# A change to a kernel

A Trainium2 kernel in raw Bass. Each change is traced through the code before it is run; then its result is given, and at the end why.

## The inputs

From the reference program:

~~~python
D_MODEL = 1024
BATCH = 1
SEQ = 256
DEPTH = 1
FOX_HEADS = 8
FOX_HEAD_DIM = 128
FOX_WIDTH = FOX_HEADS * FOX_HEAD_DIM
FOX_BLOCK = 128
GDN_HEADS = 8
GDN_HEAD_K = 128
GDN_HEAD_V = 128
GDN_K_WIDTH = GDN_HEADS * GDN_HEAD_K
GDN_V_WIDTH = GDN_HEADS * GDN_HEAD_V
GDN_CONV = 4
GDN_CONV_CH = 2 * GDN_K_WIDTH + GDN_V_WIDTH
GDN_CHUNK = 64
D_FF = 2816
FFN_CONV = 3
EPS = 1e-6
IN_SIZES = (FOX_WIDTH, FOX_WIDTH, FOX_WIDTH, FOX_HEADS,
            GDN_K_WIDTH, GDN_K_WIDTH, GDN_V_WIDTH, GDN_HEADS, GDN_HEADS, GDN_V_WIDTH,
            D_MODEL, D_MODEL)
D_IN = sum(IN_SIZES)
DEPTH_2 = 4
N_MIXERS = 3
D_FF_2 = 4 * D_MODEL
RMS_EPS = 1e-6
Q_BLOCK = 128
N_BUCKETS = 32
MAX_DISTANCE = 128
N_BIAS_HEADS = 16
A_HEADS = 16
A_HEAD_DIM = 64
IDX_HEADS = 8
IDX_DIM = 64
TOPK_MAX = 256
A_IN = A_HEADS * A_HEAD_DIM + 2 * A_HEAD_DIM + IDX_HEADS * IDX_DIM + IDX_DIM + IDX_HEADS
B_HEADS = 16
B_KV_HEADS = 4
B_HEAD_DIM = 64
WINDOW = 128
C_HEADS = 16
C_Q_RANK = 256
C_KV_RANK = 128
def setup_inputs(seed=0):
    out = dict(first_inputs(seed))
    for name, value in second_inputs(seed + 1).items():
        if name != "x":
            out[name + "_2"] = value
    return out
def setup_inputs(seed=0):
    import zlib
    import numpy as np
    out = dict(_drawn_inputs(seed))
    spreads = {}
    factors = {'a_q_gain_2': 8.0,
     'a_k_gain_2': 8.0,
     'b_q_gain_2': 8.0,
     'b_k_gain_2': 8.0,
     'c_q_a_gain_2': 8.0,
     'c_kv_a_gain_2': 7.903,
     'c_q_gain_2': 8.0,
     'c_k_gain_2': 8.0}
    for name, (base, spread) in spreads.items():
        noise = np.random.default_rng([zlib.crc32(name.encode()), seed]).standard_normal(out[name].shape)
        drawn = base * np.exp(spread * noise) if base else spread * noise
        out[name] = __import__('jax').numpy.asarray(drawn.astype(out[name].dtype))
    for name, factor in factors.items():
        out[name] = (out[name] * factor).astype(out[name].dtype)
    return out
~~~

## The kernel

This version passes the check below. Parts that the changes do not touch are left out, as marked.

~~~python
from contextlib import ExitStack
import numpy as np
import concourse.bass as bass
from concourse import mybir
P = 128
F32 = mybir.dt.float32
F32R = mybir.dt.float32r
I32 = mybir.dt.int32
ALU = mybir.AluOpType
ACT = mybir.ActivationFunctionType
AX = mybir.AxisListType.X
S = 256
NT = S // P
D = 1024
KD = D // P
EPS = 1e-6
RAW, SPL = 8, 4
CHUNK = 1024
COLS = 512
# ... lines 20 to 26 left out
BUCKETS, MAX_DIST = 32, 128
# ... lines 28 to 31 left out
    half = BUCKETS // 2
# ... lines 33 to 44 left out
def build(nc, x, norm_mix, w_in, fox_f_bias, gdn_conv_w, gdn_a_log, gdn_dt_bias, gdn_norm,
# ... lines 46 to 52 left out
    with ctx:
# ... lines 54 to 58 left out
        def sem(name):
            if name not in sems:
                sems[name] = ctx.enter_context(nc.semaphore("s_" + name))
            return sems[name]
# ... lines 63 to 65 left out
        wh = sb("wh", [P, SPL, CHUNK], F32R)
        wl = sb("wl", [P, SPL, CHUNK], F32R)
        X = sb("X", [P, NT, D])
        hTh = sb("hTh", [P, KD, S], F32R)
        hTl = sb("hTl", [P, KD, S], F32R)
        uTh = sb("uTh", [P, 4, S], F32R)
        uTl = sb("uTl", [P, 4, S], F32R)
        hid = sb("hid", [P, NT * COLS])
# ... lines 74 to 86 left out
        mhalf = sb("mhalf", [P, 64])
        lg_t = sb("lg", [P, 6, LGW])
        pts_t = sb("pts", [P, 4, 3 * P])
        def slot(n, width=SLOT, off=0):
            return A[:, n * SLOT + off:n * SLOT + off + width]
        UP = psum("UP", [P, 2 * COLS])
        AC = psum("AC", [P, 4 * COLS])
        TP = psum("TP", [P, 2 * COLS])
        def up(t, w=COLS):
            return UP[:, t * COLS:t * COLS + w]
        def acc(n, w=COLS, off=0):
            return AC[:, n * COLS + off:n * COLS + off + w]
# ... lines 99 to 103 left out
        def small(n):
            small_top[0] += n
            assert small_top[0] <= SMALL
            return sm[:, small_top[0] - n:small_top[0]]
        bias_table = nc.dram_tensor("bias_table", [AH, 3 * P], F32).ap()
        row_src = []
        def gain_rows(view, n, half=False):
            first = sum(r[1] for r in row_src)
# ... lines 112 to 148 left out
        items = []
# ... lines 150 to 158 left out
        def two_blocks(view, c0, k_tiles=KD):
            return [add_block(column_block(view, k_tiles, c0 + j * COLS, COLS)) for j in range(2)]
        def add_ffn(f):
# ... lines 162 to 181 left out
            tail = dn_chunks(n - 1)
# ... lines 183 to 196 left out
        it_ffn = [add_ffn(0)]
        layer_blocks = []
        for layer in range(layers):
# ... lines 200 to 237 left out
        split_done = sem("split_done")
        spl_free = sem("spl_free")
# ... lines 240 to 243 left out
        T_STAGES = []
# ... lines 245 to 249 left out
        O_GDN, G_FOX, G_GDN, Y_SUM = 4, 3, 5, 2
# ... lines 251 to 253 left out
        t_ffn = [add_t(Xv, g_ffn)]
        t_mix = []
        for layer in range(layers):
# ... lines 257 to 260 left out
        for layer in range(layers):
# ... lines 262 to 264 left out
        stage_of = {it: n for n, it in first_item.items()}
        whole = (t_in1,)
        rms_order = [t_in1, t_ffn[0], "final"] + [n for n in normed if n > t_ffn[0]]
        t_ready = sem("t_ready")
        t_done = sem("t_done")
        t_high = sem("t_high")
        t_split = sem("t_split")
        ss_done = sem("ss_done")
# ... lines 273 to 282 stand in the diff
        conv_step = sem("conv_step")
        gate_done = sem("gate_done")
        prod_done = sem("prod_done")
        fm_blocks = blk_gqkv + blk_fqk
# ... lines 287 to 295 left out
        def a_core():
            def half(h):
# ... lines 298 to 304 left out
        def b_core():
            def half(h):
# ... lines 307 to 336 left out
        LT = (slice(0, P), slice(P + 1, 3 * P + 1))
# ... lines 338 to 394 left out
        def small_loads(sp):
# ... lines 396 to 401 left out
            for dst, src in ((rc_bias[:, 0:8], fox_f_bias[0]), (rc_bias[:, 8:16], gdn_dt_bias[0]),
                             (rc_alog, gdn_a_log[0]), (rc_gdn, gdn_norm[0]), (rc_cq, c_q_gain_2[0]),
                             (rc_ck, c_k_gain_2[0]), (rc_sink, b_sinks_2[0])):
                sp.dma_start(dst, src.partition_broadcast(P)).then_inc(sem("rowc_in"), 16)
            sp.dma_start(posi[:, :], positions_2[0].rearrange("(t p) -> p t", p=P), allow_slow_non_contiguous=True)\
              .then_inc(sem("rowc_in"), 16)
        def ready(engine, n, half=1):
            if n == t_in1:
                engine.wait_ge(sem("x_in"), 16)
            elif n == t_gdn:
                engine.wait_ge(t_ready, 1)
            elif n == t_y:
                engine.wait_ge(t_ready, 2 + half)
            elif n in t_mix:
                engine.wait_ge(t_ready, 4 + 2 * t_mix.index(n) + half)
# ... lines 417 to 422 left out
        def item_chunks(it):
            kind, c0 = items[it][0:2]
            return range(c0, c0 + (len(items[it][2]) if kind == "block" else 4))
        def accumulated(engine, it):
            kind, c0 = items[it][0:2]
            engine.wait_ge(spl_free, c0 + (len(items[it][2]) if kind == "block" else 8 * items[it][3]))
        def rms_index(n):
            return rms_order.index(n)
        def delta_rule_act(act, A_, link, read_gate):
# ... lines 432 to 434 left out
            A_(ge[:, :, 16:24], gx[:, :, 16:24], ACT.Exp, scale=-1.0).then_inc(sem("g_exp"), 1)
# ... lines 436 to 927 left out
        def latent_pe(pe, M, transposes, b, block_mm):
# ... lines 929 to 939 left out
            for n in range(16):
# ... lines 941 to 944 left out
                dst = AC if n % 2 == 0 else TP
# ... lines 946 to 950 left out
        def _(sp):
            sp.dma_start(Xv, x[0].rearrange("(t p) d -> p t d", p=P)).then_inc(sem("x_in"), 16)
            def load(c, j=None, it=0):
                if c >= RAW:
                    sp.wait_ge(split_done, c - RAW + 1 + (8 * it if j is not None else 0))
                for off, w, src in chunks[c].pieces:
                    dst = raw_view(c)[:, :, off:off + w]
                    sp.dma_start(dst, src).then_inc(raw_in(c), 16)
            def ffn_load(c, f, up_, k, it):
# ... lines 960 to 965 left out
                elif f == 0:
                    kk, b = divmod(k, 2)
                    wd = w_down[0].rearrange("(i k p) n -> p i k n", p=P, k=2)
                    sp.dma_start(raw_view(c), wd[:, bass.ds(it, 1), kk, b * COLS:(b + 1) * COLS]).then_inc(raw_in(c), 16)
# ... lines 970 to 972 left out
                else:
                    kk, b = divmod(k, 2)
# ... lines 975 to 977 left out
            first = True
            for item in items:
                if item[0] == "block":
                    for c in range(item[1], item[1] + len(item[2])):
                        load(c)
                    if first:
                        first = False
                        small_loads(sp)
                        at = 0
                        for view, n, half in row_src[1:]:
                            for h in range(2 if half else 1):
                                dst = stage1[at:at + n, 64 * h:64 * h + 64] if half else stage1[at:at + n, :]
                                sp.dma_start(dst, view).then_inc(sem("rows_in"), 16)
                            at += n
                else:
                    _, c0, f, n = item
# ... lines 994 to 1003 left out
            for cb in range(2):
                upto(sp, "t_ready", 4 + 2 * layers + cb)
                cols = slice(cb * COLS, (cb + 1) * COLS)
                sp.dma_start(rows_out[:, :, cols], X[:, :, cols]).then_inc(sem("out_done"), 16)
            sp.wait_ge(sem("out_done"), 32)
        @block.scalar
        def _(act):
            A_ = act.activation
            chain = [0]
            def link(ins):
                chain[0] += 1
                ins.then_inc(sem("act_chain"), 1)
                act.wait_ge(sem("act_chain"), chain[0])
            def high(c, it=None):
                if it is None:
                    act.wait_ge(raw_in(c), arrive[c])
                    if c >= SPL:
                        act.wait_ge(spl_free, c - SPL + 1)
                else:
                    act.wait_ge(raw_in(c), it * per_iteration(arrive, c) + arrive[c])
                    act.wait_ge(spl_free, it * 8 + (c - SPL + 1))
                A_(wh[:, c % SPL, 0:size(c)], raw[:, c % RAW, 0:size(c)], ACT.Copy).then_inc(high_done, 1)
# ... lines 1026 to 1039 left out
            def read_block(it, dst, w, scale=None, func=ACT.Copy, square=None):
# ... lines 1041 to 1045 left out
                if square:
                    for t in range(NT):
                        to, src = square(t)
# ... lines 1049 to 1054 left out
            def sum_squares(n):
                if T_STAGES[n][1] is None:
                    return
                ready(act, n)
                square_rows(rms_index(n))
            def square_rows(q):
# ... lines 1061 to 1064 left out
                last.then_inc(ss_done, 1)
            def scaled(n):
                if T_STAGES[n][1] is not None:
                    act.wait_ge(r_done, rms_index(n) + 1)
            def high_half(n, half):
                gain = T_STAGES[n][1]
                act.wait_ge(t_done, 2 * n + half + 1)
                for quarter in range(2):
                    k0 = 4 * half + 2 * quarter
                    if gain is None:
                        last = A_(hTh[:, k0:k0 + 2, :], tpb(quarter).rearrange("p (k s) -> p k s", s=S), ACT.Copy)
                    else:
                        for k in range(2):
                            last = A_(hTh[:, k0 + k, :], tpb(quarter, S, k * S), ACT.Copy,
                                      scale=gains[:, gain + k0 + k:gain + k0 + k + 1])
                    last.then_inc(t_high, 1)
            def fox_core():
                for i in range(H1 // 2 + 3):
                    if i < H1 // 2:
                        for h in (2 * i, 2 * i + 1):
                            act.wait_ge(m_done, h + 1)
                            for t in range(NT):
                                cols = lg_t[:, h % 6, LT[t]]
# ... lines 1088 to 1091 left out
                    if 2 <= i < H1 // 2 + 2:
                        for h in (2 * i - 4, 2 * i - 3):
# ... lines 1094 to 1096 left out
                            A_(pts_t[:, h % 4, :], tpb(h % 2, 3 * P), ACT.Copy).then_inc(pe_done, 1)
                    if i >= 3:
                        for h in (2 * i - 6, 2 * i - 5):
                            act.wait_ge(pv_done, h + 1)
                            A_(hTh[:, h, :], acc(h % 2, S), ACT.Copy).then_inc(fh_done, 1)
            def att_core(n):
                hb, pb = AH * n, PAIRS * n
                seg = LTS if att_list[n].get("sink") else LT
                for i in range(PAIRS + 3):
                    if i < PAIRS:
                        for h in (2 * i, 2 * i + 1):
                            act.wait_ge(max_done, hb + h + 1)
                            for t in range(NT):
                                cols = lg_t[:, h % 6, seg[t]]
# ... lines 1111 to 1114 left out
                    if 2 <= i < PAIRS + 2:
                        if i >= 4:
                            act.wait_ge(ov_done, pb + i - 3)
                        for h in (2 * i - 4, 2 * i - 3):
                            act.wait_ge(tr_done, hb + h + 1)
                            A_(pts_t[:, h % 4, :], tpb(h % 2, 3 * P), ACT.Copy).then_inc(ev_done, 1)
                    if i >= 3:
                        act.wait_ge(ov_done, pb + i - 2)
                        A_(hTh[:, i - 3, :], acc((i - 3) % 2, S), ACT.Copy).then_inc(oh_done, 1)
# ... lines 1124 to 1134 stand in the diff
                        high(c0 + 4)
                        high_half(stage_of[it], 1)
                        sum_squares(stage_of[it])
                        high(c0 + 5)
                        high(c0 + 6)
                        scaled(stage_of[it])
                        act.wait_ge(spl_free, c0 + 4)
                        hidden_rows(lambda t: acc(2 + t))
                        high(c0 + 7)
                    else:
                        act.wait_ge(spl_free, used)
                        hidden_rows(up)
                        if nxt:
# ... lines 1148 to 1162 stand in the diff
                        else:
                            high(dn + k)
                body(0, None, True)
# ... lines 1166 to 1171 stand in the diff
            high_half(t_in1, 0)
            def feature_block(m):
                if m >= 2:
                    act.wait_ge(ft_done, m - 1)
                read_block(fm_blocks[m], lambda t: tk(m)[:, t, :], COLS, r_tok)
            def silu(m):
                act.wait_ge(fm_done, m + 1)
                part = slot(m // 2, 1024, (m % 2) * 1024)
                A_(part, part, ACT.Silu).then_inc(silu_done, 1)
# ... lines 1181 to 1211 left out
            act.wait_ge(t_ready, 5)
            square_rows(2)
            for layer in range(layers):
# ... lines 1215 to 1217 left out
                else:
# ... lines 1219 to 1226 left out
                    if kind == 0:
                        for h in range(8):
# ... lines 1229 to 1231 left out
                            A_(LG[:, h % 2, :], up(h % 2, 3 * P), ACT.Relu, scale=0.125)\
                                .then_inc(sem("ir_done"), 1)
                    gq = g_aq + lb if kind == 0 else g_bq
                    for half in range(2):
                        upto(act, "qt_done", 2 * SI[layer] + half + 1)
                        src = TP[:, :] if half == 0 else AC[:, 2 * COLS:4 * COLS]
                        A_(slot(4, 1024, 1024 * half), src, ACT.Copy, scale=gains[:, gq:gq + 1])\
                            .then_inc(sem("qc_done"), 1)
# ... lines 1240 to 1246 stand in the diff
            chain = [0]
            def link(ins):
                chain[0] += 1
                ins.then_inc(sem("pool_chain"), 1)
                pool.wait_ge(sem("pool_chain"), chain[0])
# ... lines 1252 to 1279 left out
                link(pool.memset(view, 1.0))
                select(view, -w, [[-2 * w, n], [0, w]], 1, 0.0)
                select(view, 2 * w - 1, [[2 * w, n], [0, w]], -1, 0.0)
            pool.nop().then_inc(sem("const_done"), 1)
            def rms(q):
# ... lines 1285 to 1290 stand in the diff
                link(pool.tensor_tensor(ss, ss, mhalf[:, 0:NT], ALU.pow))
                pool.tensor_tensor(r_tok, r_tok, ss, ALU.mult).then_inc(r_done, 1)
            rms(0)
            pool.wait_ge(sem("rel_built"), 1)
            pool.dma_start(bias_table, stage_bt).then_inc(sem("bias_out"), 16)
            upto(pool, "nr_in", 1)
            pool.tensor_tensor(nr, nr, mhalf[:, 0:32], ALU.pow).then_inc(sem("nr_done"), 1)
# ... lines 1298 to 1324 left out
            pool.tensor_tensor(oss, oss, mhalf[:, 0:16], ALU.pow).then_inc(sem("ro_done"), 1)
            pool.wait_ge(t_ready, 1)
# ... lines 1327 to 1337 left out
            pool.wait_ge(t_split, 4 * t_y + 4)
            pool.wait_ge(sem("bias_out"), 16)
            load_bias(0)
            pool.dma_start(slot(2, D), norm_final.partition_broadcast(P)).then_inc(sem("nf_in"), 16)
# ... lines 1342 to 1344 left out
            for layer in range(layers):
# ... lines 1346 to 1350 left out
                if kind == 2:
# ... lines 1352 to 1354 left out
                    pool.tensor_tensor(lat_ss, lat_ss, mhalf[:, 0:4], ALU.pow).then_inc(sem("lr_done"), 1)
                    for n in range(2):
                        upto(pool, "h3_in", n + 1)
                        pool.tensor_tensor(hss[:, 32 * n:32 * n + 32], hss[:, 32 * n:32 * n + 32], mhalf[:, 0:32],
                                           ALU.pow).then_inc(sem("h3_done"), 1)
                else:
# ... lines 1361 to 1372 left out
                    for h in range(AH):
# ... lines 1374 to 1379 left out
                                pool.tensor_copy(lg_t[:, h % 6, c:c + 1], nsink[:, h:h + 1])
                        pool.tensor_tensor(BM[:, h % 2, 0:P], BIAS[:, h, P:S], mask[:, 0:P], ALU.add)
                        pool.tensor_tensor(BM[:, h % 2, P:3 * P], BIAS[:, h, :], mask[:, P:3 * P], ALU.add)\
                            .then_inc(bm_done, 1)
# ... lines 1384 to 1394 stand in the diff
            chain = [0]
            def link(ins):
                chain[0] += 1
                ins.then_inc(sem("dve_chain"), 1)
                dve.wait_ge(sem("dve_chain"), chain[0])
            def rest(c, it=None):
                dve.wait_ge(high_done, c + 1 if it is None else it * 8 + (c + 1))
                n = size(c)
                V.tensor_tensor(wl[:, c % SPL, 0:n], raw[:, c % RAW, 0:n], wh[:, c % SPL, 0:n].bitcast(F32),
                                ALU.subtract).then_inc(split_done, 1)
            def ahead(it, between=None):
                if it < len(items):
                    cs_ = list(item_chunks(it))
                    for i, c in enumerate(cs_):
                        rest(c)
# ... lines 1410 to 1416 stand in the diff
                            between()
                        if i == 0 and it - 1 in stage_of and items[it - 1][0] == "block":
                            low_half(stage_of[it - 1], 1)
                            if it - 1 == after_final:
                                final_norm()
            def final_norm():
                dve.wait_ge(r_done, 3)
                upto(dve, "nf_in", 16)
                for half in range(2):
                    cols = slice(half * COLS, (half + 1) * COLS)
# ... lines 1427 to 1430 left out
            def low_half(n, half):
                gain = T_STAGES[n][1]
                for quarter in range(2):
                    k0 = 4 * half + 2 * quarter
                    dve.wait_ge(t_high, 4 * n + 2 * half + quarter + 1)
                    if gain is None:
                        last = V.tensor_tensor(hTl[:, k0:k0 + 2, :], tpb(quarter).rearrange("p (k s) -> p k s", s=S),
                                               hTh[:, k0:k0 + 2, :].bitcast(F32), ALU.subtract)
                    else:
                        for k in range(2):
                            last = V.scalar_tensor_tensor(hTl[:, k0 + k, :], tpb(quarter, S, k * S),
                                                          gains[:, gain + k0 + k:gain + k0 + k + 1],
                                                          hTh[:, k0 + k, :].bitcast(F32), ALU.mult, ALU.subtract)
                    last.then_inc(t_split, 1)
            def fox_core():
                for i in range(H1 // 2 + 3):
# ... lines 1447 to 1467 left out
                    if i >= 3:
                        for h in (2 * i - 6, 2 * i - 5):
                            dve.wait_ge(fh_done, h + 1)
                            V.tensor_tensor(hTl[:, h, :], acc(h % 2, S), hTh[:, h, :].bitcast(F32),
                                            ALU.subtract).then_inc(o_done, 1)
            def att_core(n):
# ... lines 1474 to 1476 left out
                for i in range(PAIRS + 3):
# ... lines 1478 to 1502 left out
                    if i >= 3:
                        dve.wait_ge(oh_done, pb + i - 2)
                        V.tensor_tensor(hTl[:, i - 3, :], acc((i - 3) % 2, S), hTh[:, i - 3, :].bitcast(F32),
                                        ALU.subtract).then_inc(ol_done, 1)
            def ffn(f, it):
                n, b = it_n[f], it_base[f]
                c0 = items[it][1]
                cv = slot(0, 1024).rearrange("p (k s) -> p k s", s=S)
                fc = fconvw[:, :, :]
                def conv(j, static):
                    def w(tap, k):
                        tile = (k // 2) * 22 + k % 2
                        if static is None:
                            return fc[:, tap, bass.ds(j * 2 + tile, 1)]
                        return fc[:, tap, 2 * static + tile:2 * static + tile + 1]
                    dve.wait_ge(ut_done, j + (b + 1))
                    for tap in (2, 1, 0):
                        d = 2 - tap
                        for k in range(4):
                            src = TP[:, k * S:(k + 1) * S - d]
                            if tap == 2:
                                last = V.tensor_scalar(cv[:, k, :], src, w(tap, k), None, ALU.mult)
                            else:
                                last = V.scalar_tensor_tensor(cv[:, k, d:S], src, w(tap, k), cv[:, k, d:S],
                                                              ALU.mult, ALU.add)
                        last.then_inc(conv_step, 1)
                        dve.wait_ge(conv_step, j * 3 + (3 * b + 3 - tap))
                def body(j, nxt, begin=False):
                    if nxt:
                        for k in range(4):
# ... lines 1533 to 1550 stand in the diff
                        else:
                            rest(c0 + 8 * (n - 1) + 4 + k)
                body(0, True, True)
# ... lines 1554 to 1563 stand in the diff
                    g = gid(it)
                    accumulated(dve, it)
                    for t in range(NT):
                        v = X[:, t, j * COLS:(j + 1) * COLS]
                        last = V.tensor_tensor(v, v, bank(g, t), ALU.add)
                    last.then_inc(blk_free(g), 1)
                for j, it in enumerate(blocks):
                    ahead(it + 1, lambda: add(j, it))
            upto(dve, "gt_done", 1)
            V.tensor_copy(gains[:, 0:KD], up(0, KD)).then_inc(sem("gains_done"), 1)
# ... lines 1574 to 1576 left out
            def conv4(m):
                dve.wait_ge(ft_done, m + 1)
                dst = slot(m // 2, 1024, (m % 2) * 1024).rearrange("p (k s) -> p k s", s=S)
                for tap in (3, 2, 1, 0):
                    d = 3 - tap
                    for k in range(4):
                        w = convw[:, tap * 24 + 4 * m + k:tap * 24 + 4 * m + k + 1]
                        src = TP[:, k * S:(k + 1) * S - d]
# ... lines 1585 to 1645 left out
            last.then_inc(t_ready, 1)
# ... lines 1647 to 1656 left out
            for n, (blocks, gate, gated) in enumerate(((blk_bf, G_FOX, blk_gf), (blk_bg, G_GDN, blk_gg))):
                for j, it in enumerate(blocks):
# ... lines 1659 to 1662 left out
                    for t in range(NT):
                        cols = slice(j * COLS, (j + 1) * COLS)
                        dst = tok(Y_SUM)[:, t, cols] if n == 0 else tok(gate)[:, t, cols]
                        last = V.tensor_tensor(dst, tok(gate)[:, t, cols], bank(g, t), ALU.mult)
                    last.then_inc(blk_free(g), 1)
                    if n == 1:
                        evacuated(dve, it)
                        V.tensor_tensor(tok(Y_SUM)[:, :, cols], tok(Y_SUM)[:, :, cols], tok(gate)[:, :, cols],
                                        ALU.add).then_inc(t_ready, 1)
            upto(dve, "x_again", 16)
            residual_blocks(blk_wo)
# ... lines 1674 to 1680 stand in the diff
                if kind == 2:
                    latent_dve(dve, V, link, b, ahead)
                else:
# ... lines 1684 to 1693 stand in the diff
        @block.tensor
        def _(pe):
            M = pe.matmul
            second_half = [None]
            att_wait = [None]
            def use(c, it, outs, lh, ll, k0, first, last):
                pe.wait_ge(split_done, c + 1 if it is None else it * 8 + (c + 1 - 8))
                ch = chunks[c]
                w_hi = wh[:, c % SPL, 0:size(c)].rearrange("p (k n) -> p k n", k=ch.nk)
                w_lo = wl[:, c % SPL, 0:size(c)].rearrange("p (k n) -> p k n", k=ch.nk)
                for k in range(ch.nk):
                    if second_half[0] is not None and lh is hTh and (k0 + k) % 2 == 0:
                        pe.wait_ge(t_split, second_half[0] + (k0 + k) // 2 + 1)
                        if k0 + k == KD - 2:
                            second_half[0] = None
                    if att_wait[0] is not None:
                        pe.wait_ge(att_wait[0][0], att_wait[0][1] + k0 + k + 1)
                        if k0 + k == KD - 1:
                            att_wait[0] = None
                    for t in range(NT):
                        a_hi = lh[:, k0 + k, t * P:(t + 1) * P]
                        a_lo = ll[:, k0 + k, t * P:(t + 1) * P]
# ... lines 1716 to 1721 stand in the diff
                if n is not None:
                    if n in whole:
                        stage_half(n, 0)
                        if n == t_in1:
                            upto(pe, "mix_in", 16)
                            transposes([(up(0, KD), stage0[0:KD, :])], sem("gt_done"))
                            upto(pe, "gains_done", 1)
                    hidden(n)
                _, c0, cs_, g = items[it]
                if g >= 2:
                    pe.wait_ge(blk_free(g), g // 2)
                k0 = k_first
# ... lines 1734 to 1741 left out
            def transposes(pairs, signal):
# ... lines 1743 to 1745 left out
                last.then_inc(signal, 1)
            def stage_half(n, half):
                src = T_STAGES[n][0]
                ready(pe, n, half)
                if half == 1:
                    pe.wait_ge(t_split, 4 * n + 2)
                transposes([(TP[:, k * S + t * P:k * S + (t + 1) * P],
                             src[:, t, (4 * half + k) * P:(4 * half + k + 1) * P])
                            for k in range(4) for t in range(NT)], t_done)
            def hidden(n):
                second_half[0] = 4 * n
            def fox_core():
                for i in range(H1 // 2 + 3):
                    if i < H1 // 2:
                        for h in (2 * i, 2 * i + 1):
                            if h >= 2:
                                pe.wait_ge(m_done, h - 1)
                            dst = acc(2 + h % 2, 3 * P)
# ... lines 1764 to 1789 left out
            def att_core(n):
                c = att_list[n]
                hb, pb = AH * n, PAIRS * n
                for i in range(PAIRS + 3):
# ... lines 1794 to 1807 left out
                    if i >= 3:
# ... lines 1809 to 1812 left out
                        dst = lambda h: AC[64 * (h % 2):64 * (h % 2) + 64, (p % 2) * COLS:(p % 2) * COLS + S]
# ... lines 1814 to 1819 left out
            def ffn(f, it):
                n, b = it_n[f], it_base[f]
                c0 = items[it][1]
                ups = [up(t) for t in range(NT)]
                def up_mm(c, j, outs=ups, mid=None, at=None):
                    for k in range(4):
                        use(c + k, j, outs, hTh, hTl, 2 * k, k == 0, k == 3)
                        if k == at:
                            mid()
# ... lines 1829 to 1845 stand in the diff
                hidden(stage_of[it])
                up_mm(c0, None, [acc(2 + t) for t in range(NT)], lambda: stage_half(stage_of[it], 1), 0)
                up_mm(c0 + 4, None, ups, lambda: transpose_hidden(0), 1)
                pe.wait_ge(ul_done, b + 1)
                dn_mm(c0 + 8, None, True, False)
                transpose_hidden(1)
                with pe.Fori(2, n) as j:
                    up_mm(c0 + 4, j)
                    pe.wait_ge(ul_done, j + b)
                    dn_mm(c0 + 8, j, False, False)
# ... lines 1856 to 1861 stand in the diff
                if m >= 1:
                    pe.wait_ge(fm_done, m)
                transposes([(TP[:, k * S + t * P:k * S + (t + 1) * P], tk(m)[:, t, k * P:(k + 1) * P])
                            for k in range(4) for t in range(NT)], ft_done)
            for m in range(6):
# ... lines 1867 to 1872 left out
                if m == 2:
                    upto(pe, "rows_in", 16 * sum(2 if half else 1 for _, _, half in row_src[1:]))
                    evacuated(pe, fm_blocks[1])
                    transposes([(acc(0, n_gain_rows - KD), stage1[0:n_gain_rows - KD, :])], sem("gt_done"))
# ... lines 1877 to 1903 left out
            for layer in range(layers):
                b, kind = layer_blocks[layer], layer % 3
                if kind == 2:
                    latent_pe(pe, M, transposes, b, block_mm)
                else:
                    short_pe(pe, M, transposes, b, block_mm, layer)
                att_core(layer)
                if gid(b["out"][0]) % 2:
# ... lines 1912 to 1918 stand in the diff
        "a_w_in_2", "a_q_gain_2", "a_k_gain_2", "a_w_out_2",
        "b_w_in_2", "b_q_gain_2", "b_k_gain_2", "b_sinks_2", "b_w_out_2",
        "c_w_in_2", "c_q_a_gain_2", "c_w_q_b_2", "c_kv_a_gain_2", "c_w_kv_b_2", "c_q_gain_2", "c_k_gain_2",
        "c_w_out_2"]
# ... lines 1923 to 1935 left out
~~~

## The check

Each version is built for the chip and then run in the instruction-level simulator with its race detector on. The run must end, and the outputs must be finite and agree with the reference within bounds. A version can fail by a data race, a semaphore race, a deadlock, NaN or inf, wrong values, a read of memory that it has not written, or a refusal by the build. The simulator fills memory that was never written with NaN and refuses most reads of bytes that still belong to an earlier tile.

## Change 1, to the kernel above

~~~diff
--- before.py
+++ after.py
@@ -273,10 +273,12 @@
         r_done = sem("r_done")
         ss = small(2)
         r_tok = small(2)
+        r_sq = small(2)
         it_n = [items[i][3] for i in it_ffn]
         it_base = [sum(it_n[:f]) for f in range(layers + 1)]
+        u_base = [2 * b - it_n[0] if b else 0 for b in it_base]
         hid_done = sem("hid_done")
-        sq_done = sem("sq_done")
+        relu_done = sem("relu_done")
         ut_done = sem("ut_done")
         uh_done = sem("uh_done")
         ul_done = sem("ul_done")
@@ -1124,11 +1126,9 @@
             def ffn(f, it):
                 n, b = it_n[f], it_base[f]
                 c0 = items[it][1]
-                squared = f > 0
                 def hidden_rows(src):
                     for t in range(NT):
-                        last = A_(hid[:, t * COLS:(t + 1) * COLS], src(t), ACT.Relu if squared else ACT.Copy,
-                                  scale=r_tok[:, t:t + 1])
+                        last = A_(hid[:, t * COLS:(t + 1) * COLS], src(t), ACT.Copy, scale=r_tok[:, t:t + 1])
                     last.then_inc(hid_done, 1)
                 def body(j, used, nxt):
                     if used is None:
@@ -1148,15 +1148,11 @@
                             for k in range(4):
                                 high(c0 + 4 + k, j)
                     dn = c0 + 8 if nxt else c0 + 8 * (n - 1) + 4
-                    if squared:
-                        act.wait_ge(ut_done, j + (b + 1))
-                        A_(uTh[:, :, :], TP[:, :].rearrange("p (k s) -> p k s", s=S), ACT.Copy).then_inc(uh_done, 1)
-                    else:
-                        act.wait_ge(conv_step, j * 3 + 3 * (b + 1))
-                        A_(slot(0, 512), slot(0, 512), ACT.Silu).then_inc(gate_done, 1)
-                        act.wait_ge(prod_done, j + (b + 1))
-                        A_(uTh[:, 0:2, :], slot(1, 512).rearrange("p (k s) -> p k s", s=S), ACT.Copy)\
-                            .then_inc(uh_done, 1)
+                    act.wait_ge(conv_step, j * 3 + 3 * (b + 1))
+                    A_(slot(0, 512), slot(0, 512), ACT.Silu).then_inc(gate_done, 1)
+                    act.wait_ge(prod_done, j + (b + 1))
+                    A_(uTh[:, 0:2, :], slot(1, 512).rearrange("p (k s) -> p k s", s=S), ACT.Copy)\
+                        .then_inc(uh_done, 1)
                     for k in range(4):
                         if nxt:
                             high(dn + k, j)
@@ -1166,6 +1162,49 @@
                 with act.Fori(1, n - 1) as j:
                     body(j, j * 8 + c0, True)
                 body(n - 1, c0 + 8 * (n - 1), False)
+            def ffn_squared(f, it):
+                n, b = it_n[f], it_base[f]
+                c0 = items[it][1]
+                def u_high(j, half):
+                    act.wait_ge(hid_done, j + (b + 1))
+                    A_(uTh[:, 2 * half:2 * half + 2, :],
+                       hid[:, half * COLS:(half + 1) * COLS].rearrange("p (k s) -> p k s", s=S), ACT.Copy)\
+                        .then_inc(uh_done, 1)
+                def relu(src):
+                    A_(hid[:, :], src, ACT.Relu).then_inc(relu_done, 1)
+                high(c0 + 4)
+                high_half(stage_of[it], 1)
+                sum_squares(stage_of[it])
+                high(c0 + 5)
+                high(c0 + 6)
+                act.wait_ge(ss_done, rms_index(stage_of[it]) + 1)
+                act.wait_ge(spl_free, c0 + 4)
+                relu(AC[:, 2 * COLS:4 * COLS])
+                high(c0 + 7)
+                u_high(0, 0)
+                u_high(0, 1)
+                for k in range(4):
+                    high(c0 + 8 + k)
+                with act.Fori(1, n - 1) as j:
+                    act.wait_ge(spl_free, j * 8 + c0)
+                    relu(UP[:, :])
+                    for half in range(2):
+                        high(c0 + 4 + 2 * half, j)
+                        high(c0 + 5 + 2 * half, j)
+                        u_high(j, half)
+                    for k in range(4):
+                        high(c0 + 8 + k, j)
+                tail = c0 + 8 * (n - 1) + 4
+                act.wait_ge(spl_free, tail - 4)
+                relu(UP[:, :])
+                high(tail)
+                high(tail + 1)
+                act.wait_ge(spl_free, tail - 2)
+                u_high(n - 1, 0)
+                high(tail + 2)
+                act.wait_ge(spl_free, tail)
+                u_high(n - 1, 1)
+                high(tail + 3)
             act.dma_start(stage0[0:KD, :], row_src[0][0]).then_inc(sem("mix_in"), 16)
             ahead(0)
             upto(act, "gains_done", 1)
@@ -1240,7 +1279,7 @@
                 att_core(layer)
                 for it in b["out"]:
                     ahead(it + 1)
-                ffn(layer + 1, it_ffn[layer + 1])
+                ffn_squared(layer + 1, it_ffn[layer + 1])
                 ahead(it_ffn[layer + 1] + 1)
         @block.gpsimd
         def _(pool):
@@ -1285,6 +1324,11 @@
                 pool.wait_ge(ss_done, q + 1)
                 link(pool.tensor_scalar(r_tok, ss, 1.0 / D, EPS, ALU.mult, ALU.add))
                 pool.tensor_tensor(r_tok, r_tok, mhalf[:, 0:NT], ALU.pow).then_inc(r_done, 1)
+            def rms_squared(q):
+                pool.wait_ge(ss_done, q + 1)
+                link(pool.tensor_scalar(r_sq, ss, 1.0 / D, EPS, ALU.mult, ALU.add))
+                link(pool.tensor_tensor(r_sq, r_sq, mhalf[:, 0:NT], ALU.pow))
+                pool.tensor_tensor(r_sq, r_sq, r_sq, ALU.mult).then_inc(r_done, 1)
             def rms_after_final(q):
                 pool.wait_ge(ss_done, q + 1)
                 link(pool.tensor_scalar(ss, ss, 1.0 / D, EPS, ALU.mult, ALU.add))
@@ -1384,11 +1428,7 @@
                 if layer == 2:
                     pool.wait_ge(ov_done, 3 * PAIRS)
                     load_bias(1)
-                rms(rms_index(t_ffn[layer + 1]))
-                b0, n = it_base[layer + 1], it_n[layer + 1]
-                with pool.Fori(0, n) as j:
-                    pool.wait_ge(hid_done, j + (b0 + 1))
-                    pool.tensor_tensor(hid[:, :], hid[:, :], hid[:, :], ALU.mult).then_inc(sq_done, 1)
+                rms_squared(rms_index(t_ffn[layer + 1]))
         @block.vector
         def _(dve):
             V = dve
@@ -1410,7 +1450,7 @@
                         if i == 0 and it in stage_of and stage_of[it] in t_mix:
                             f = items[it - 1]
                             dve.wait_ge(spl_free, f[1] + 8 * f[3] - 2)
-                            add_to_x(t_ready, 0)
+                            add_to_x(t_ready, 0, f[2])
                         if i == min(1, len(cs_) - 1) and it in stage_of and stage_of[it] not in whole:
                             low_half(stage_of[it], 0)
                         if i == len(cs_) - 2 and between is not None:
@@ -1533,18 +1573,13 @@
                             rest(c0 + 4 + k, j)
                             if begin and k == 0:
                                 low_half(stage_of[it], 1)
-                    if f > 0:
-                        dve.wait_ge(uh_done, j + (b + 1))
-                        V.tensor_tensor(uTl[:, :, :], TP[:, :].rearrange("p (k s) -> p k s", s=S),
-                                        uTh[:, :, :].bitcast(F32), ALU.subtract).then_inc(ul_done, 1)
-                    else:
-                        conv(j, None if nxt else n - 1)
-                        dve.wait_ge(gate_done, j + (b + 1))
-                        V.tensor_tensor(slot(1, 512), slot(0, 512), slot(0, 512, 512), ALU.mult).then_inc(prod_done, 1)
-                        dve.wait_ge(prod_done, j + (b + 1))
-                        dve.wait_ge(uh_done, j + (b + 1))
-                        V.tensor_tensor(uTl[:, 0:2, :], slot(1, 512).rearrange("p (k s) -> p k s", s=S),
-                                        uTh[:, 0:2, :].bitcast(F32), ALU.subtract).then_inc(ul_done, 1)
+                    conv(j, None if nxt else n - 1)
+                    dve.wait_ge(gate_done, j + (b + 1))
+                    V.tensor_tensor(slot(1, 512), slot(0, 512), slot(0, 512, 512), ALU.mult).then_inc(prod_done, 1)
+                    dve.wait_ge(prod_done, j + (b + 1))
+                    dve.wait_ge(uh_done, j + (b + 1))
+                    V.tensor_tensor(uTl[:, 0:2, :], slot(1, 512).rearrange("p (k s) -> p k s", s=S),
+                                    uTh[:, 0:2, :].bitcast(F32), ALU.subtract).then_inc(ul_done, 1)
                     for k in range(4):
                         if nxt:
                             rest(c0 + 8 + k, j)
@@ -1554,10 +1589,52 @@
                 with dve.Fori(1, n - 1) as j:
                     body(j, True)
                 body(n - 1, False)
-            def add_to_x(signal, cb):
+            def ffn_squared(f, it):
+                n, b, ub = it_n[f], it_base[f], u_base[f]
+                c0 = items[it][1]
+                def relu_squared(j, src):
+                    dve.wait_ge(relu_done, j + (b - it_n[0] + 1))
+                    V.tensor_tensor(hid[:, :], src, hid[:, :], ALU.mult).then_inc(hid_done, 1)
+                def u_low(j, half):
+                    dve.wait_ge(uh_done, j * 2 + (ub + half + 1))
+                    V.tensor_tensor(uTl[:, 2 * half:2 * half + 2, :],
+                                    hid[:, half * COLS:(half + 1) * COLS].rearrange("p (k s) -> p k s", s=S),
+                                    uTh[:, 2 * half:2 * half + 2, :].bitcast(F32), ALU.subtract).then_inc(ul_done, 1)
+                rest(c0 + 4)
+                low_half(stage_of[it], 1)
+                rest(c0 + 5)
+                rest(c0 + 6)
+                relu_squared(0, AC[:, 2 * COLS:4 * COLS])
+                rest(c0 + 7)
+                u_low(0, 0)
+                u_low(0, 1)
+                for k in range(4):
+                    rest(c0 + 8 + k)
+                with dve.Fori(1, n - 1) as j:
+                    relu_squared(j, UP[:, :])
+                    for half in range(2):
+                        rest(c0 + 4 + 2 * half, j)
+                        rest(c0 + 5 + 2 * half, j)
+                        u_low(j, half)
+                    for k in range(4):
+                        rest(c0 + 8 + k, j)
+                tail = c0 + 8 * (n - 1) + 4
+                relu_squared(n - 1, UP[:, :])
+                rest(tail)
+                rest(tail + 1)
+                u_low(n - 1, 0)
+                rest(tail + 2)
+                u_low(n - 1, 1)
+                rest(tail + 3)
+            def add_to_x(signal, cb, f):
+                if f > 0:
+                    dve.wait_ge(r_done, rms_index(t_ffn[f]) + 1)
                 for t in range(NT):
-                    last = V.tensor_tensor(X[:, t, cb * COLS:(cb + 1) * COLS],
-                                           X[:, t, cb * COLS:(cb + 1) * COLS], acc(2 * t + cb), ALU.add)
+                    v = X[:, t, cb * COLS:(cb + 1) * COLS]
+                    if f > 0:
+                        last = V.scalar_tensor_tensor(v, acc(2 * t + cb), r_sq[:, t:t + 1], v, ALU.mult, ALU.add)
+                    else:
+                        last = V.tensor_tensor(v, v, acc(2 * t + cb), ALU.add)
                 last.then_inc(signal, 1)
             def residual_blocks(blocks, last_signal=None):
                 def add(j, it):
@@ -1674,7 +1751,7 @@
             ffn(0, it_ffn[0])
             def second_columns(f):
                 accumulated(dve, it_ffn[f])
-                add_to_x(t_ready, 1)
+                add_to_x(t_ready, 1, f)
             ahead(it_ffn[0] + 1, lambda: second_columns(0))
             for layer in range(layers):
                 b, kind = layer_blocks[layer], layer % 3
@@ -1684,10 +1761,10 @@
                     short_dve(dve, V, link, b, ahead, layer)
                 att_core(layer)
                 residual_blocks(b["out"])
-                ffn(layer + 1, it_ffn[layer + 1])
+                ffn_squared(layer + 1, it_ffn[layer + 1])
                 if layer == layers - 1:
                     dve.wait_ge(spl_free, items[it_ffn[layer + 1]][1] + 8 * it_n[layer + 1] - 2)
-                    add_to_x(t_ready, 0)
+                    add_to_x(t_ready, 0, layer + 1)
                     second_columns(layer + 1)
                 else:
                     ahead(it_ffn[layer + 1] + 1, lambda: second_columns(layer + 1))
@@ -1716,6 +1793,22 @@
                         M(outs[t], a_hi, w_hi[:, k, :], start=first and k == 0, stop=False)
                         M(outs[t], a_hi, w_lo[:, k, :], start=False, stop=False)
                         ins = M(outs[t], a_lo, w_hi[:, k, :], start=False, stop=last and k == ch.nk - 1)
+                ins.then_inc(spl_free, 1)
+            def use_across(c, it, outs, k0):
+                pe.wait_ge(split_done, c + 1 if it is None else it * 8 + (c + 1 - 8))
+                w_hi = wh[:, c % SPL, :].rearrange("p (k n) -> p k n", n=COLS)
+                w_lo = wl[:, c % SPL, :].rearrange("p (k n) -> p k n", n=COLS)
+                if second_half[0] is not None:
+                    pe.wait_ge(t_split, second_half[0] + k0 // 2 + 1)
+                    if k0 == KD - 2:
+                        second_half[0] = None
+                for k in range(2):
+                    a_hi, a_lo = hTh[:, k0 + k, :], hTl[:, k0 + k, :]
+                    for m, out_ in enumerate(outs):
+                        cols = slice(m * P, (m + 1) * P)
+                        M(out_, w_hi[:, k, cols], a_hi, start=k0 + k == 0 and m % 2 == 0, stop=False)
+                        M(out_, w_hi[:, k, cols], a_lo, start=False, stop=False)
+                        ins = M(out_, w_lo[:, k, cols], a_hi, start=False, stop=k0 + k == KD - 1 and m % 2 == 1)
                 ins.then_inc(spl_free, 1)
             def block_mm(it, lh=hTh, ll=hTl, k_first=0, tail=None):
                 n = stage_of.get(it)
@@ -1829,17 +1922,13 @@
                 def dn_mm(c, j, first, last, nxt=None):
                     for k in range(4):
                         kk, cb = (k % 2, k // 2) if last else (k // 2, k % 2)
-                        use(c + k, j, [acc(2 * t + cb) for t in range(NT)], uTh, uTl,
-                            (2 if f > 0 else 1) * kk, first and kk == 0, last and kk == 1)
+                        use(c + k, j, [acc(2 * t + cb) for t in range(NT)], uTh, uTl, kk,
+                            first and kk == 0, last and kk == 1)
                         if k == 2 and nxt is not None:
                             stage_half(nxt, 0)
                 def transpose_hidden(j):
-                    if f > 0:
-                        pe.wait_ge(sq_done, j + (b - it_base[1] + 1))
-                        cols = lambda t, k: hid[:, t * COLS + k * P:t * COLS + (k + 1) * P]
-                    else:
-                        pe.wait_ge(hid_done, j + (b + 1))
-                        cols = lambda t, k: hid[:, t * COLS + k * P:t * COLS + (k + 1) * P]
+                    pe.wait_ge(hid_done, j + (b + 1))
+                    cols = lambda t, k: hid[:, t * COLS + k * P:t * COLS + (k + 1) * P]
                     transposes([(TP[:, k * S + t * P:k * S + (t + 1) * P], cols(t, k))
                                 for k in range(4) for t in range(NT)], ut_done)
                 nxt = stage_of.get(it + 1)
@@ -1856,6 +1945,32 @@
                     transpose_hidden(j)
                 pe.wait_ge(ul_done, b + n)
                 dn_mm(c0 + 4 + 8 * (n - 1), None, False, True, None if nxt in whole else nxt)
+            def ffn_squared(f, it):
+                n, b, ub = it_n[f], it_base[f], u_base[f]
+                c0 = items[it][1]
+                def up_mm(c, j, dst, mid=None):
+                    for k in range(4):
+                        use_across(c + k, j, [dst[:, m * S:(m + 1) * S] for m in range(4)], 2 * k)
+                        if k == 0 and mid is not None:
+                            stage_half(mid, 1)
+                def dn_mm(c, j, i, first, last, nxt=None):
+                    for k in range(4):
+                        kk, cb = (k % 2, k // 2) if last else (k // 2, k % 2)
+                        if k in (0, 1 if last else 2):
+                            pe.wait_ge(ul_done, i + (kk + 1))
+                        use(c + k, j, [acc(2 * t + cb) for t in range(NT)], uTh, uTl, 2 * kk,
+                            first and kk == 0, last and kk == 1)
+                        if k == 2 and nxt is not None:
+                            stage_half(nxt, 0)
+                hidden(stage_of[it])
+                up_mm(c0, None, AC[:, 2 * COLS:4 * COLS], stage_of[it])
+                up_mm(c0 + 4, None, UP)
+                dn_mm(c0 + 8, None, ub, True, False)
+                with pe.Fori(2, n) as j:
+                    pe.wait_ge(hid_done, j + b)
+                    up_mm(c0 + 4, j, UP)
+                    dn_mm(c0 + 8, j, j * 2 + (ub - 2), False, False)
+                dn_mm(c0 + 4 + 8 * (n - 1), None, ub + 2 * (n - 1), False, True, stage_of.get(it + 1))
             upto(pe, "ident_done", 1)
             def feature_transpose(m):
                 evacuated(pe, fm_blocks[m])
@@ -1912,7 +2027,7 @@
                     pe.wait_ge(ol_done, PAIRS * (layer + 1))
                 for it in b["out"]:
                     block_mm(it, tail=stage_of.get(it + 1))
-                ffn(layer + 1, it_ffn[layer + 1])
+                ffn_squared(layer + 1, it_ffn[layer + 1])
 _INS = ["x", "norm_mix", "w_in", "fox_f_bias", "gdn_conv_w", "gdn_a_log", "gdn_dt_bias", "gdn_norm",
         "w_branch_fox", "w_branch_gdn", "w_out", "norm_ffn", "w_up", "ffn_conv_w", "w_down", "norm_final",
         "positions_2", "rel_bias_2", "norm_mix_2", "norm_mlp_2", "w_up_2", "w_down_2",
~~~

### Trace

1. The hunks in diff order.
- Setup: `r_sq = small(2)`, `u_base`, and `relu_done` in place of `sq_done`.
- ACT `ffn`: loses its squared branch.
- ACT `ffn_squared`: new; touches `hid`, `uTh`, UP, AC banks 2 and 3, `relu_done`, `uh_done`.
- ACT call site: renamed.
- Pool: `rms_squared` writes `r_sq`; the `hid` squaring loop goes.
- DVE `ahead`: passes `f[2]`.
- DVE `ffn`: loses its squared branch.
- DVE `ffn_squared`: new; touches `hid`, `uTl`, `hid_done`, `ul_done`. `add_to_x` scales by `r_sq`.
- DVE call sites: renamed, or given an `f`.
- PE: `use_across`, a trimmed `ffn`, the new `ffn_squared` and its call.

2. Is the algebra right? Before, relu(r·u) was squared and fed to the down product. Now relu(u)·u equals relu(u)², and r² is applied per token in `scalar_tensor_tensor(v, acc, r_sq[:, t:t+1], v, mult, add)`. r is positive and the down product is linear per row, so the result is equal. `rms_squared` links its first two steps and signals `r_done` from the last; `add_to_x` waits `r_done`. Values agree.

3. `use_across`: stationary `w_hi[:, k, cols]` is 128 by 128 and moving `hTh[:, k0+k, :]` is 128 by 256, so the output is 128 features by 256 tokens. Outputs m = 0,1 share one bank and m = 2,3 the next. Does the missing start on odd m accumulate stale data? At k0+k = 0, m = 0 starts and clears the whole bank's bits; m = 1 then finds clear bits and overwrites. The Trainium skill's PSUM page gives this idiom for disjoint columns. No second start comes before k0+k = 7. Closed.

4. Semaphore bases, with f = 1 and n0 = `it_n[0]`. The first ffn leaves `uh_done` and `ul_done` at n0; `u_base` is 2·n0 − n0 = n0. The first `dn_mm` waits n0+1 and n0+2. At j = 2 the base is ub+2, then +1 and +2: iteration 1's halves. For f = 2 the base is n0 + 2·n1, which matches. `relu_done` starts at zero and waits j + b − n0 + 1. `hid_done` goes up once per iteration in both forms. All agree.

5. Operands. `relu_squared` has one PSUM input and one SBUF input, legal for VectorE. ACT reads two PSUM banks in one access, and the skill's advanced page allows reads over several banks. `r_sq` is a per-partition scalar in SBUF. Pool touches only SBUF. `small(2)` is bounded by `SMALL`, whose value is left out.

6. Chunk order on PE, relative to c0: up0 is 0..3, up1 4..7, dn0 8..11, up2 12..15, dn1 16..19, and so on. Is `uTh` free when `u_high(1, half)` writes it? `high(c0+4, 1)` and `high(c0+5, 1)` are chunks 12 and 13, waiting `spl_free` c0+9 and c0+10, so dn0's kk = 0 chunks are finished. Half 1 follows chunk 15, whose wait is c0+12. The tail has explicit waits tail−2 and tail. `u_low` follows `uh_done`, so `uTl` is covered too. Closed.

7. UP: up2 is preceded by `pe.wait_ge(hid_done, j + b)` with j = 2, meaning `relu_squared(1)` is done. ACT's relu precedes it through `relu_done`. AC banks 2 and 3: dn0 waits `ul_done`, which lies behind `relu_squared(0)` on DVE. Closed.

8. Now `hid`. `relu(j)` overwrites all 1024 columns on ACT. The readers of iteration j−1 are `relu_squared` and `u_low` on DVE and `u_high` on ACT. Does anything order `u_low(j-1, ·)` before `relu(j)`?
First trip: ACT runs `u_high(0,0)`, `u_high(0,1)`, `high(c0+8)` to `high(c0+11)`, then `act.wait_ge(spl_free, j * 8 + c0)` = c0+8, then `relu(UP[:, :])`. The highs wait `spl_free` c0+5 to c0+8, plus raw arrivals. `spl_free` c0+8 is PE finishing chunk c0+7, for which `use_across` waits `split_done` c0+8, raised by DVE's `rest(c0 + 7)`.

9. On DVE the order is `rest(c0 + 7)`, `u_low(0, 0)`, `u_low(0, 1)`. Both reads of `hid` come after the increment PE needed. Their own signal, `ul_done`, is waited on by PE only in `dn_mm(c0 + 8, ...)`, after up1. So the chain that releases `relu(1)` contains neither read.

10. Might raw arrival supply the edge? The printed `load` waits `split_done` at c − RAW + 1; for chunk c0+11 that is c0+4, earlier than `rest(c0 + 7)`. The `ffn_load` waits are left out; an edge past `u_low(0, 1)` would need `split_done` c0+9, five above the printed form's c0+4. The printed lines show no such edge.

11. Middle trip: `relu(2)` waits `spl_free` c0+16, which is up2 finished. Up2's last use waits `split_done` c0+16, raised by `rest(c0 + 7, 1)` (chunk c0+15). DVE issues `u_low(1, 0)` before the rest of chunks 14 and 15, so that half is covered; `u_low(1, 1)` is issued after chunk 15. The highs of chunks 16 to 19 wait `spl_free` only up to c0+16. Thus `hid[:, COLS:2*COLS]` is read by `u_low(1, 1)` and overwritten by `relu(2)` with nothing between them.

12. Last trip: `act.wait_ge(spl_free, tail - 4)` with tail−4 = c0+8(n−1) is again only up(n−1) finished. `u_low(n-2, 1)` is signalled to dn(n−2), whose chunks come later. The same gap stands.

13. What did the removed form have? `hid` was read by PE transposes, and by Pool's squaring before them; PE program order put those before the uses that raise `spl_free`. The new reader `u_low` is on DVE, and the unchanged style of wait does not reach it. In time the read probably comes first, since four highs stand between, but timing is not an order.

14. Remaining places. The accumulated first columns wait for 8n−2 chunks, consistent with the last dn's kk-inner order. `f[2]` is the item's f in `_, c0, f, n = item`. Next layer's `rms_squared` overwrites `r_sq` only after `ss_done`, behind `t_ready` from the additions that read it. No cyclic wait shows: PE needs `ul_done`, DVE needs `uh_done`, and ACT's tail waits name chunks PE can already consume.

15. Forecast: values, bases and PSUM use close. The earliest fault met is the write of `hid` by `relu(1)` against the reads by `u_low(0, 0)` and `u_low(0, 1)`, repeated for half 1 on each trip. The missing edge holds on every schedule; actual overlap is only possible. With the race detector on, a data race is expected. The main doubt is whether a left-out wait supplies the edge.

Verdict before the run: it fails with a data race (chance of passing: 24 in 100).

### Result

The version failed with a data race.

~~~text
RaceCondition: Single-core race (core 0)
WRITE(t_hid) without proper synchronization with prior op READ(t_hid) which is DVE instruction #963, but this WRITE is only synchronized with DVE instructions through #962.
Prior Instruction I-5003 : DVE TensorTensor wait:S[s_uh_done]>=12 out=[dt.float32r@t_uTl_set:[[1024, 128], [1, 512]]] in=[dt.float32@t_hid_set:[[1024, 128], [1, 512]], dt.float32@t_uTh_set:[[1024, 128], [1, 512]]] op=AluOpType.subtract  update:S[s_ul_done]++1
Current Instruction I-2015 : ACT Activation wait:S[s_spl_free]>=R[Activation_tmp_2012] out=[dt.float32@t_hid_set:[[1024, 128], [1, 1024]]] in=[dt.float32@p_UP_set:[[1024, 128], [1, 1024]], 0, 1, 0] func=ActivationFunctionType.Relu  update:S[s_relu_done]++1
~~~

## Trying a fix

Steps 8 and 9 found it: instruction #963, waiting `uh_done` >= 12, is likely `u_low(0, 0)`, with `ub` = 11; I-2015 is the loop's `relu`. Steps 11 and 12 name its repeats. ACT must wait for `ul_done` before both later `relu` calls.

~~~diff
--- before.py
+++ after.py
@@ -1188,4 +1188,5 @@
                 with act.Fori(1, n - 1) as j:
                     act.wait_ge(spl_free, j * 8 + c0)
+                    act.wait_ge(ul_done, j * 2 + u_base[f])
                     relu(UP[:, :])
                     for half in range(2):
@@ -1197,4 +1198,5 @@
                 tail = c0 + 8 * (n - 1) + 4
                 act.wait_ge(spl_free, tail - 4)
+                act.wait_ge(ul_done, u_base[f] + 2 * (n - 1))
                 relu(UP[:, :])
                 high(tail)
~~~

Before `relu(j)`, `ul_done` reaches `ub` + 2j exactly when `u_low(j-1, 1)` has finished, so both halves are covered on every trip and at the tail. Later increments need `uh_done` from later ACT work, so they follow the wait. No cycle arises: `u_low(j-1, 1)` needs only earlier highs, `relu(j-1)` and `u_high`. `relu(0)` is already behind the preceding down product. A second fault behind left-out lines remains the main risk. Chance of passing: 83 in 100.

The patched version passed the check.

The pass bears out the two `ul_done` waits: the loop's wait orders the reported write, and the tail's wait orders the repeat that step 12 names. The patched version was not run on a chip. They cure the fault. The try's "ACT must wait" is too strong: by the printed lines, issuing the fourth `rest` after both `u_low` calls would also order them, untested. The tail hunk was not tested alone.

## Why change 1 failed

The rule is from the message and the Trainium skill's architecture page: engines run independently, and unsynchronised access to one memory is a real hazard. Before the change PE's transposes read `hid`, and PE's program order put them before the last of the uses that the next write's `spl_free` wait counts. A chip could compute a wrong `uTl`.

The trace in hindsight. The forecast was right. Steps 8 and 9 decided it, and steps 11 and 12 named the same gap on later trips and the tail. Recounted: c0+8 at j=1, c0+16 at j=2, `tail - 4` = c0+8(n−1), and the load wait c0+4 for chunk c0+11. Step 10 rested on left-out `ffn_load` waits; the failing run settles that they supply no edge for the first read.

To carry over. When a buffer gains a compute reader on another engine, follow the waits in front of the overwriting instruction back to the last compute instruction they prove finished on that reader's engine, and check that the new read is not issued after it.
